# A change to a kernel

A Trainium2 kernel in Tile. Each change is traced through the code before it is run; then its result is given, and at the end why.

## The inputs

From the reference program:

~~~python
D_MODEL = 1024
BATCH = 1
SEQ = 256
DEPTH = 2
DEC_BATCH = 1
DEC_SEQ = 512
PAST_LEN = 128
EPS = 1e-6
NEG_INF = -1e30
Q_BLOCK = 128
CONV_CH = 256
CONV_WIDTH = 31
SGU_CH = 256
SGU_GROUPS = 4
SGU_CHUNK = 128
MLA_HEADS = 4
MLA_Q_RANK = 256
MLA_KV_RANK = 128
MLA_NOPE = 64
MLA_ROPE = 32
MLA_V = 64
MLA_THETA = 10000.0
DIL_GROUPS = ((128, 1), (512, 4), (2048, 16))
N_DIL = 3
DIL_HEADS = 4
DIL_HEAD_DIM = 64
ROPE_THETA = 500000.0
ROPE_DIMS = DIL_HEAD_DIM // 4
N_BRANCH = 4
D_FF = 2816
FFN_CONV_WIDTH = 3
N_A = 2 * CONV_CH
N_B = 2 * SGU_CH
N_C = MLA_Q_RANK + MLA_KV_RANK + MLA_ROPE
N_D = 3 * N_DIL * DIL_HEADS * DIL_HEAD_DIM
N_G = N_BRANCH * D_MODEL
N_IN = N_A + N_B + N_C + N_D + N_G
IN_SPLITS = (N_A, N_A + N_B, N_A + N_B + N_C, N_A + N_B + N_C + N_D)
kernel_name = 'hybrid_gated_encoder'
~~~

The reference program's inputs, by name, type and shape:

~~~text
x_prompt: float32 [1, 256, 1024]
x_sample: float32 [1, 512, 1024]
attn_norm: float32 [2, 1024]
w_in: float32 [2, 1024, 7840]
conv_w: float32 [2, 31, 256]
conv_b: float32 [2, 256]
conv_ln_g: float32 [2, 256]
conv_ln_b: float32 [2, 256]
conv_w_o: float32 [2, 256, 1024]
sgu_ln_g: float32 [2, 256]
sgu_ln_b: float32 [2, 256]
sgu_w_s: float32 [2, 4, 128, 128]
sgu_b_s: float32 [2, 4, 128]
sgu_w_o: float32 [2, 256, 1024]
mla_g_cq: float32 [2, 256]
mla_g_ckv: float32 [2, 128]
mla_w_uq: float32 [2, 256, 384]
mla_w_ukv: float32 [2, 128, 512]
mla_g_qn: float32 [2, 96]
mla_g_kn: float32 [2, 96]
mla_w_o: float32 [2, 256, 1024]
dil_g_qn: float32 [2, 64]
dil_g_kn: float32 [2, 64]
dil_w_o: float32 [2, 256, 1024]
w_out: float32 [2, 1024, 1024]
ffn_norm: float32 [2, 1024]
ffn_w_up: float32 [2, 1024, 5632]
ffn_conv_w: float32 [2, 3, 5632]
ffn_conv_b: float32 [2, 5632]
ffn_w_down: float32 [2, 2816, 1024]
~~~

## The kernel

This version passes the check below. Parts that the changes do not touch are left out, as marked.

~~~python
import math
from contextlib import ExitStack, contextmanager
import numpy as np
import concourse.bass as bass
import concourse.tile as tile
from concourse import mybir
F32 = mybir.dt.float32
F32R = mybir.dt.float32r
I32 = mybir.dt.int32
AF = mybir.ActivationFunctionType
ALU = mybir.AluOpType
AX = mybir.AxisListType
DEPTH = 2
EPS = 1e-6
BIG = 1e30
NS, NP = 512, 256
NT = NS + NP
SEQS = ((0, 4), (4, 2))
GATE_ORDER = (2, 1, 3, 0)
NFF = 22
FF_PLAIN = 3
HALF = NT // 2
FF_SEQ = (("u", 0), ("u", 1), ("u", 2), ("u", 3), ("u", 4), ("d", 0, 2), ("u", 5), ("u", 6), ("d", 2, 4), ("u", 7),
          ("u", 8), ("u", 9), ("u", 10), ("d", 6, 4), ("u", 11), ("u", 12), ("u", 13), ("u", 14), ("d", 10, 4),
          ("u", 15), ("u", 16), ("u", 17), ("u", 18), ("u", 19), ("d", 14, 2), ("u", 20), ("u", 21), ("d", 16, 2),
          ("d", 18, 4))
MC = {}
FC = {}
HC = {}
def _table(dst, items):
    o = 0
    for name, n in items:
        dst[name] = (o, n)
        o += n
    return o
N_MC = _table(MC, (("conv_w", 62), ("conv_b", 2), ("cln_g", 2), ("cln_b", 2), ("sgu_b", 4), ("gcq", 2), ("gckv", 1), ("mrow", 64), ("drow", 32), ("mcol", 2), ("dcol", 2)))
N_FC = _table(FC, (("an", 8), ("fn", 8), ("fw", 132), ("fb", 44)))
N_HC = _table(HC, (("ident", 128), ("qs", 1), ("m0", 256), ("m2s", 128), ("m1p", 128), ("m2p", 128),
                   ("dc0", 48), ("ds0", 48), ("dc1", 48), ("ds1", 48), ("mc", 96), ("ms", 96)))
N_HK = N_HC - 384
def fm_units(w):
    K, M = w.shape
    a = w.reshape(K // 512, 4, 128, M // 128, 128).transpose(3, 0, 2, 1, 4)
    return a.reshape(M // 128, K // 512, 128, 512)
def layer_units(i, l):
    w_in = i["w_in"][l]
    out = []
    def tok(w):
        for k in range(w.shape[0] // 128):
            out.append(w[128 * k:128 * k + 128])
    def pair(w):
        K, M = w.shape
        a = w.reshape(K // 256, 2, 128, M).transpose(0, 2, 1, 3).reshape(K // 256, 128, 2 * M)
        out.extend(a)
    zd = w_in[:, 1440:3744].reshape(1024, 3, 3, 256)
    tok(w_in[:, 1024:1440])
    fa = fm_units(w_in[:, 0:512])
    for m in (2, 0, 3, 1):
        out.extend(fa[m])
    for g in range(3):
        tok(np.concatenate([zd[:, 0, g], zd[:, 1, g]], axis=1))
        pair(zd[:, 2, g])
    tok(w_in[:, 512:1024])
    wo = (i["conv_w_o"][l], i["sgu_w_o"][l], i["mla_w_o"][l], i["dil_w_o"][l])
    for b in GATE_ORDER:
        fg = fm_units(w_in[:, 3744 + 1024 * b:3744 + 1024 * b + 1024])
        fo = wo[b].reshape(2, 128, 4, 2, 128).transpose(2, 1, 3, 0, 4).reshape(4, 128, 512)
        for m in range(8):
            out.extend(fg[m])
            if m % 2 == 0:
                out.append(fo[m // 2])
# ... lines 72 to 75 left out
    wd = i["ffn_w_down"][l]
    for step in FF_SEQ:
        j0 = step[1]
        if step[0] == "u":
# ... lines 80 to 88 left out
def rope_np(pos, dims, theta):
    inv = np.exp(np.float32(-math.log(theta)) * np.arange(0, dims, 2, dtype=np.float32) / np.float32(dims))
    ang = pos.astype(np.float32)[:, None] * inv.astype(np.float32)[None, :]
    return np.cos(ang).astype(np.float32), np.sin(ang).astype(np.float32)
def host_consts():
    c = np.zeros((128, N_HC), np.float32)
    def put(name, a):
        o, n = HC[name]
        c[:, o:o + n] = a.reshape(128, n)
# ... lines 98 to 121 left out
    def put(dst, tab, name, a):
        o, n = tab[name]
        dst[:, o:o + n] = np.broadcast_to(a, (128, n)) if a.ndim == 1 else a.reshape(128, n)
    def col(a):
        return a.reshape(-1, 128).T
# ... lines 127 to 152 left out
    def __init__(self, out, a, b=None, name=None, done=(), last=0):
        self.out, self.a, self.b, self.name = out, a, b, name
        self.done, self.last = done, last
def layer_feeds(l, n, loads):
    n_ff = sum(4 if x[0] == "u" else 2 * x[2] for x in FF_SEQ)
    out, late = [], []
    def load(u, add=None):
        loads.append((l, u, add))
        return len(loads) - 1
    def plain(u):
        k = load(u)
        return Feed("raw", k, done=(k,), last=k)
    out += [plain(u) for u in range(n - n_ff)]
    u = n - n_ff
    for step in FF_SEQ:
        if step[0] == "d" or step[1] < FF_PLAIN:
            c = 2 * step[2] if step[0] == "d" else 4
            new = [plain(u + i) for i in range(c)]
# ... lines 171 to 188 left out
    def __init__(self, net, n, w):
        self.net, self.n, self.w, self.have = net, n, w, []
    def __len__(self):
        return self.n * (512 // self.w)
    def __getitem__(self, k):
        per = 512 // self.w
        while len(self.have) <= k // per:
            self.have.append(self.net.unit())
        hi, lo = self.have[k // per]
        o = self.w * (k % per)
        return hi[:, o:o + self.w], lo[:, o:o + self.w]
class Net:
    WB = 9
    RB = 9
    SB = 3
    NW = 25
    T_HI = 3.0
    T_ADD = 5.0
    T_SUM = 0.7
    T_LO = 0.7
    NB = 24
    def __init__(self, ctx, tc, depth, widths, xin, wu, mcd, fcd, mud, hcd, out):
# ... lines 211 to 213 left out
        def pool(name, **kw):
            return ctx.enter_context(tc.tile_pool(name=name, bufs=1, **kw))
# ... lines 216 to 230 left out
    def h(self, name):
        o, n = HC[name]
        return self.hc[:, o:o + n] if o < N_HK else self.rc[:, o - N_HK:o - N_HK + n]
    def m(self, name):
        o, n = MC[name]
        return self.mct[:, o:o + n]
    def f(self, name):
        o, n = FC[name]
        return self.fct[:, o:o + n]
    @contextmanager
    def phase(self, name, ns, nmm):
        with self.tc.tile_pool(name=name, bufs=1) as self.pm, \
                self.tc.tile_pool(name=name + "ps", bufs=1, space=bass.MemoryType.PSUM) as self.pps:
            self.ns, self.nmm = ns, nmm
            yield
    def nm(self, s):
        self.n += 1
        return f"{s}_{self.n}"
    def mm_ps(self):
        return self.pps.tile([128, 1024], F32, tag="mm", name=self.nm("mm"), bufs=self.nmm)
    def ps(self, shape=(128, 512)):
        return self.pps.tile(list(shape), F32, tag="ps", name=self.nm("ps"), bufs=8 - 2 * self.nmm)
    def st(self, n):
        return self.pc.tile([128, n], F32, tag=f"st{(n + 7) // 8}", name=self.nm("st"), bufs=8)
    def b(self, shape=(128, NT), dt=F32):
        return self.ph.tile(list(shape), dt, tag="b", name=self.nm("b"), bufs=self.NB)
    def s(self, n=512):
        return self.pm.tile([128, n], F32, tag="s", name=self.nm("s"), bufs=self.ns)
    def q(self, us):
        self.now += us
        self.pump()
        self.step(self.now)
    def step(self, t):
# ... lines 264 to 270 left out
        if self.slow and self.slow[0][0] <= t:
# ... lines 272 to 274 left out
            except StopIteration:
                self.slow.pop(0)
                if self.slow:
                    self.slow[0][0] = self.now
    def go_fast(self, gen, delay=0.0):
        self.fast.append([self.now + delay, gen])
    def go(self, gen):
        e = [self.now, gen]
        self.slow.append(e)
        return e
    def drain_one(self):
        self.now = max(self.now, min(x[0] for x in self.fast))
        self.step(self.now)
    def drain(self, e=None):
        while (e in self.slow) if e is not None else (self.slow or self.fast):
            t = min([x[0] for x in self.fast] + [x[0] for x in self.slow[:1]])
            self.now = max(self.now, t)
            self.step(self.now)
# ... lines 293 to 307 left out
    def room(self, n, live=0):
        return 2 * (self.live + live) + len(self.raws) + len(self.sums) + n <= self.NW
    def w(self, n, name, dt=F32):
        return self.pw.tile([128, n], dt, tag="w", name=self.nm(name), bufs=self.NW)
    def load_raw(self, most=RB):
        while self.di < len(self.loads) and len(self.raws) < most and self.room(1, 1):
            l, i, add = self.loads[self.di]
            n = self.widths[i]
            raw = self.w(n, "raw")
            self.nc.sync.dma_start(out=raw, in_=self.wu[l, i, :, 0:n])
            self.raws[self.di] = raw
            self.t_raw[self.di] = self.now
            if add is not None:
                self.adds.append((self.now + self.T_HI, raw, self.wu[l, add, :, 0:n]))
                self.t_raw[self.di] += self.T_ADD
            self.di += 1
    def add_raw(self, t):
        while self.adds and self.adds[0][0] <= t:
            _, raw, src = self.adds.pop(0)
            self.nc.gpsimd.dma_start(out=raw, in_=src, accum_op=ALU.add)
    def can_sum(self):
        if self.fs >= len(self.feeds):
            return False
        f = self.feeds[self.fs]
        return f.last < self.di and not (f.out == "sum" and (len(self.sums) >= self.SB or not self.room(1)))
    def t_due(self):
        return self.t_raw[self.feeds[self.fs].last] + self.T_HI
# ... lines 335 to 348 left out
    def put_hi(self):
        raw = self.src[self.fh]
        self.live += 1
        hi = self.w(raw.shape[1], "whi", F32R)
        self.nc.scalar.copy(hi, raw)
        self.hi[self.fh] = hi
        self.t_hi[self.fh] = self.now
        self.fh += 1
    def put_lo(self):
        f = self.feeds[self.fl]
        raw, hi = self.src.pop(self.fl), self.hi.pop(self.fl)
        lo = self.w(raw.shape[1], "wlo", F32R)
        self.nc.vector.tensor_sub(lo, raw, hi.bitcast(F32))
        self.ready.append((hi, lo))
        for k in f.done:
            (self.sums if isinstance(k, str) else self.raws).pop(k)
        self.fl += 1
    def unit(self):
        while not self.ready:
            if self.fl < self.fh:
                self.put_lo()
            elif self.fh < self.fs:
                self.put_hi()
            else:
                self.load_raw()
                self.put_src()
        self.load_raw()
        return self.ready.pop(0)
    def units(self, n, w):
        return Units(self, n, w)
    def release(self):
        self.live -= 1
    def split(self, hi, lo, src, scale=1.0):
        nc = self.nc
        if isinstance(scale, float) and scale == 1.0:
            nc.scalar.copy(hi, src)
            nc.vector.tensor_sub(lo, src, hi.bitcast(F32))
        else:
            nc.scalar.activation(hi, src, AF.Identity, scale=scale)
            nc.vector.scalar_tensor_tensor(lo, src, scale, hi.bitcast(F32), op0=ALU.mult, op1=ALU.subtract)
    def fm(self, segs, wts, xs, rel=0, k0=0, more=False):
        nc = self.nc
        K = len(xs)
# ... lines 392 to 402 left out
    def halves(self, p):
        return ((p[:, 0:HALF], 0, HALF), (p[:, 512:512 + HALF], HALF, NT))
    def full(self, p):
        return ((p[:, 0:NS], 0, NS), (p[:, NS:NT], NS, NT))
    def tr(self, out, x):
        self.nc.tensor.transpose(out, x, self.ident)
    def tm(self, outs, wts, rel=0):
        nc = self.nc
        n = outs[0][0].shape[-1]
        for k in range(8):
            hh, hl = self.hs[k]
            wh, wl = wts[k]
            for ap, cols in outs:
                for i, (x, w) in enumerate(((hh, wh), (hh, wl), (hl, wh))):
                    nc.tensor.matmul(ap, x[:, cols], w, start=(k == 0 and i == 0), stop=(k == 7 and i == 2))
            if rel and k % rel == rel - 1:
                self.release()
            self.q(3 * n * len(outs) / 2400.0)
    def rsqrt(self, ms, n):
        r = self.st(n)
        self.nc.gpsimd.tensor_tensor(r, ms, self.mhalf[:, 0:n], op=ALU.pow)
        return r
    def norm_begin(self):
        t = self.pc.tile([128, NT], F32, tag="ssq", name=self.nm("ssq"))
        self.ssq = t
        self.rbc = t
        self.rt = {0: self.pc.tile([128, 8], F32, tag="rt0", name=self.nm("rt0"), bufs=2),
                   NS: self.pc.tile([128, 4], F32, tag="rt1", name=self.nm("rt1"), bufs=2)}
        self.xg = {0: [], NS: []}
        self.hs = [(self.ph.tile([128, NT], F32R, tag="hh", name=self.nm("hh"), bufs=8),
                    self.ph.tile([128, NT], F32R, tag="hl", name=self.nm("hl"), bufs=8)) for _ in range(8)]
    def x_gen(self, k, x, g, c0, c1):
# ... lines 435 to 445 left out
        if k:
            nc.gpsimd.tensor_add(self.ssq[:, c0:c1], self.ssq[:, c0:c1], t)
    def x_in(self, k, x, g, c0, c1):
        e = [self.now, self.x_gen(k, x, g, c0, c1)]
        self.xg[c0].append(e)
        e[0] += next(e[1])
        self.fast.append(e)
    def sq_gen(self, k, x, c0, c1):
        nc = self.nc
        if k == 0:
            nc.scalar.activation(self.ssq[:, c0:c1], x[:, c0:c1], AF.Square)
            yield 0.0
            return
        t = self.s(c1 - c0)
        nc.scalar.activation(t, x[:, c0:c1], AF.Square)
        yield 0.9
        nc.gpsimd.tensor_add(self.ssq[:, c0:c1], self.ssq[:, c0:c1], t)
    def sq_in(self, k, x, c0, c1):
        e = [self.now, self.sq_gen(k, x, c0, c1)]
        self.xg[c0].append(e)
        e[0] += next(e[1])
        self.fast.append(e)
    def hnorm_gen(self, c0, g):
# ... lines 469 to 487 left out
        yield 0.7
        cols = slice(c0, c0 + HALF)
        nc.scalar.copy(self.rbc[:, cols], bc[:, 0:HALF])
        del bc
        yield 0.5
        late = None
        for k in range(8):
            h = self.xs[k][:, cols]
            nc.vector.scalar_tensor_tensor(h, h, g[:, k:k + 1], self.rbc[:, cols], op0=ALU.mult, op1=ALU.mult)
            late = self.split_late(late, self.hs[k][0][:, cols], self.hs[k][1][:, cols], h)
            yield 1.1
        self.split_late(late)
    def hnorm(self, c0, delay, g):
        e = [self.now + delay, None, 0]
        e[1] = self.hnorm_gen(c0, g)
        self.nrm[c0] = e
        self.fast.append(e)
    def split_late(self, late, hi=None, lo=None, src=None):
        if hi is not None:
            self.nc.scalar.copy(hi, src)
        if late is not None:
            self.nc.vector.tensor_sub(late[1], late[2], late[0].bitcast(F32))
        return hi, lo, src
# ... lines 511 to 538 left out
    def t3_gen(self):
        late = None
        b = slice(HALF, NT)
        for k in range(4):
            late = self.split_late(late, self.hs[k][0][:, b], self.hs[k][1][:, b], self.xs[k][:, b])
            self.tx["T3"].append(tuple(t[:, b] for t in self.hs[k]))
            yield 0.8
        self.split_late(late)
        self.xs = None
    def run_out(self, e, n=None):
        if any(x is e for x in self.fast):
            for dt in e[1]:
                if n is not None and e[2] >= n:
                    e[0] = self.now + dt
                    return
            self.fast = [x for x in self.fast if x is not e]
    def x_done(self, c0):
        for e in self.xg[c0]:
            self.run_out(e)
        self.xg[c0] = []
    def norm_gen(self, c0, dil, after, e):
        nc = self.nc
        n = 4 if c0 == 0 else 2
        self.x_done(c0)
        cols = [slice(c0 + 128 * t, c0 + 128 * t + 128) for t in range(n)]
        if dil:
            cols += [slice(c0 + t, c0 + 128 * n, n) for t in range(n)]
        stp = self.ps()
        for i, c in enumerate(cols):
            nc.tensor.matmul(stp[:, i:i + 1], self.ssq[:, c], self.ones[:, 0:1], start=True, stop=True)
        w = len(cols)
# ... lines 570 to 583 left out
    def norm(self, c0, dil, delay, after=5.5):
        e = [self.now + delay, None, 0]
        e[1] = self.norm_gen(c0, dil, after, e)
        self.nrm[c0] = e
        self.fast.append(e)
    def finish(self, c0, n=None):
        e = self.nrm.get(c0)
        if e and not (n is not None and e[2] >= n):
            self.run_out(e, n)
    def r_of(self, g, t):
        r, n, i = (self.rt[0], 4, t) if t < 4 else (self.rt[NS], 2, t - 4)
        i += n * int(g > 0)
        return r[:, i:i + 1]
    def bin_tiles(self):
        return [(self.b(dt=F32R), self.b(dt=F32R)) for _ in range(2)]
    def to_bin(self, b, src, t, scale=1.0):
        nc = self.nc
        p = self.ps([128, 2, 128])
        for f in range(2):
            self.tr(p[:, f, :], src[:, 128 * f:128 * f + 128])
        for f in range(2):
            self.split(b[f][0][:, 128 * t:128 * t + 128], b[f][1][:, 128 * t:128 * t + 128], p[:, f, :], scale)
    def rope_tables(self, dst, cos, sin, row, n, sc):
        nc = self.nc
        r = row.rearrange("p (a h n) -> p a h n", a=2, h=2)
        nc.vector.tensor_scalar_mul(r[:, 0], r[:, 0], sc)
        for i, tb in enumerate((cos, sin)):
            for a in range(2):
                for h in range(2):
                    nc.vector.tensor_mul(dst[:, i, :, a, n * h:n * h + n], tb.rearrange("p (t n) -> p t n", t=6),
                                         r[:, a, h].unsqueeze(1).broadcast_to([128, 6, n]))
    def rope(self, eng, r, tab, t, nt, n):
        nc = self.nc
        shp = [128, 2 * nt, 4, 2 * n]
        w = self.pm.tile(shp, F32, tag="rt", name=self.nm("rt"), bufs=1)
        c, sn = (tab[:, i, t:t + nt].rearrange("p t a n -> p (t a) n").unsqueeze(2).broadcast_to(shp)
                 for i in range(2))
        eng.tensor_mul(w, r, sn)
        eng.tensor_mul(r, r, c)
        eng.tensor_sub(r[:, :, :, 0:n], r[:, :, :, 0:n], w[:, :, :, n:2 * n])
        eng.tensor_add(r[:, :, :, n:2 * n], r[:, :, :, n:2 * n], w[:, :, :, 0:n])
    def pipe(self, jobs, w):
        n = len(jobs)
        for i in range(n + 2):
            for group in (((0, 0), (6, 2)), ((1, 0), (3, 1)), ((2, 0), (4, 1), (5, 2))):
                for f, back in group:
                    j = i - back - int(f == 6)
                    if 0 <= j < n:
                        jobs[j][f]()
                yield w / 3.0
        for j in (n - 1,):
            jobs[j][6]()
# ... lines 636 to 655 left out
    def mla_sums(self, t, c):
        nc = self.nc
        j = self.s(256)
        nc.scalar.activation(j, c[:, 0:256], AF.Square, accum_out=self.css[:, t:t + 1])
        nc.scalar.activation(j[:, 0:128], c[:, 256:384], AF.Square, accum_out=self.css[:, 6 + t:7 + t])
        nc.scalar.activation(j[:, 128:160], c[:, 384:416], AF.Square, accum_out=self.kr[:, t:t + 1])
        yield 0.0
    def mla(self):
# ... lines 664 to 669 left out
        wuq, wuk = self.b(), self.b((128, 512))
        nc.sync.dma_start(out=wuq, in_=self.mud[self.l, :, 0:768])
        nc.sync.dma_start(out=wuk, in_=self.mud[self.l, :, 768:1280])
        tab = self.b((128, 2, 6, 2, 32))
        self.rope_tables(tab, self.h("mc"), self.h("ms"), self.m("mrow"), 16, -(96.0 ** -0.5))
# ... lines 675 to 693 left out
        held = []
        for t in range(8):
# ... lines 696 to 701 left out
            if t >= 6:
                continue
            cols = slice(128 * t, 128 * t + 128)
            pq, pk = self.ps(), self.ps()
            for k in range(2):
                nc.tensor.matmul(pq[:, 0:384], cT[k][:, cols], wuq[:, 384 * k:384 * k + 384], start=(k == 0),
                                 stop=(k == 1))
            nc.tensor.matmul(pk, cT[2][:, cols], wuk, start=True, stop=True)
            yield 0.3
            qk.append(self.b())
            d = qk[t].rearrange("p (a h d) -> p a h d", a=2, h=4)
            nc.gpsimd.tensor_copy(d[:, 1, :, 64:96], self.cz[t][:, 384:416].unsqueeze(1).broadcast_to([128, 4, 32]))
            ss = self.st(8)
            sq1, sq2 = self.s(384), self.s(256)
# ... lines 716 to 751 left out
    def mla_job(self, t0, n, t, hh, qkT, v, b, sh):
        nc = self.nc
        S = 128 * n
        e = {}
        def score():
            e["sc"] = sc = self.ps()
            nc.tensor.matmul(sc[:, 0:S], qkT[hh][:, 128 * t:128 * t + 128], qkT[4 + hh][:, 128 * t0:128 * t0 + S],
                             start=True, stop=True)
        def low():
            e["mn"] = mn = self.st(1)
            nc.vector.tensor_reduce(mn, e["sc"][:, 0:S], axis=AX.X, op=ALU.min)
        def expo():
            e["P"] = P = self.s(S)
            if hh == 0:
                sh["l"] = self.st(4)
            nc.scalar.activation(P, e.pop("sc")[:, 0:S], AF.Exp, bias=e["mn"], scale=-1.0,
                                 accum_out=sh["l"][:, hh:hh + 1])
        def turn():
            P = e.pop("P")
            e["pt"] = pt = self.ps()
            for kb in range(n):
                self.tr(pt[:, 128 * kb:128 * kb + 128], P[:, 128 * kb:128 * kb + 128])
        def copy():
            e["PT"] = PT = self.s(S)
            pt = e.pop("pt")
            if hh % 2:
                nc.scalar.copy(PT, pt[:, 0:S])
            else:
                nc.vector.tensor_copy(PT, pt[:, 0:S])
        def value():
            if hh == 0:
                sh["po"] = self.ps((128, 4, 64))
            PT = e.pop("PT")
            for kb in range(n):
                nc.tensor.matmul(sh["po"][:, hh, :], PT[:, 128 * kb:128 * kb + 128],
                                 v[(t0 + kb) // 3][:, (t0 + kb) % 3, 64 * hh:64 * hh + 64], start=(kb == 0),
                                 stop=(kb == n - 1))
        def done():
            if hh == 3:
                r = self.st(4)
                nc.vector.reciprocal(r, sh["l"])
                mo = self.pm.tile([128, 256], F32, tag="mo", name=self.nm("mo"), bufs=2)
                nc.vector.tensor_mul(mo.rearrange("p (h d) -> p h d", h=4), sh["po"],
                                     r.unsqueeze(2).broadcast_to([128, 4, 64]))
                sh.clear()
                self.go_fast(self.late_bin(b, mo, t), 1.0)
        return score, low, expo, turn, copy, value, done
    def late_bin(self, b, o, t, scale=1.0):
        self.to_bin(b, o, t, scale)
        yield 0.0
    def dcols(self, g, t):
        if g == 0:
            return slice(128 * t, 128 * t + 128)
        if t < 4:
            return slice(t, NS, 4)
        return slice(NS + t - 4, NT, 2)
    def dil_proj(self, g):
# ... lines 809 to 812 left out
        for t in range(0, 6, 2):
            p = self.mm_ps()
            ss = self.st(16)
            ds = []
            zs = [p[:, 0:512], p[:, 512:1024]]
            self.tm([(zs[x], self.dcols(g, t + x)) for x in range(2)], us, rel=int(t == 4))
            for x in range(2):
                r = self.r_of(g, t + x)
                sq = self.s()
                nc.scalar.activation(sq, zs[x], AF.Square, scale=r)
                d = self.b((128, 512))
                nc.scalar.activation(d, zs[x], AF.Identity, scale=r)
                ds.append(d)
                self.go_fast(self.dil_sum(sq, ss[:, 8 * x:8 * x + 8]), 0.8 + 0.6 * x)
            self.go_fast(self.dil_norm(g, t, ds, ss, qT, kT), 2.0)
        us = self.units(4, 256)
        v = [self.b((128, 3, 256)) for _ in range(2)]
# ... lines 830 to 836 left out
    def dil_tables(self):
        nc = self.nc
        dr = self.st(32)
        nc.vector.tensor_copy(dr, self.m("drow"))
        self.rope_tables(self.dtab[:, 0], self.h("dc0"), self.h("ds0"), self.m("drow"), 8, -0.125)
        self.rope_tables(self.dtab[:, 1], self.h("dc1"), self.h("ds1"), dr, 8, -0.125)
        dcol = self.m("dcol")
        nc.vector.tensor_mul(dcol[:, 0:1], dcol[:, 0:1], self.h("qs")[:, 0:1])
        yield 0.0
    def dil_sum(self, sq, dst):
        self.nc.vector.tensor_reduce(dst, sq.rearrange("p (h d) -> p h d", h=8), axis=AX.X, op=ALU.add)
        yield 0.0
    def dil_norm(self, g, t, ds, ss, qT, kT):
# ... lines 850 to 855 left out
        for x in range(2):
            d = ds[x].rearrange("p a h d -> p (a h) d")
            nc.vector.tensor_mul(d, d, r[:, 8 * x:8 * x + 8].unsqueeze(2).broadcast_to([128, 8, 64]))
            self.rope(nc.gpsimd, ds[x][:, :, :, 0:16], self.dtab[:, int(g > 0)], t + x, 1, 8)
            ds[x] = d
        yield 6.5
        dcol = self.m("dcol")
        for x in range(2):
            q = self.ps([128, 4, 128])
            for i in range(4):
                self.tr(q[:, i, :], ds[x][:, 2 * i:2 * i + 2, :])
            cols = slice(128 * (t + x), 128 * (t + x) + 128)
            for i in range(2):
                nc.scalar.activation(qT[i][:, cols], q[:, i, :], AF.Identity, scale=dcol[:, 0:1])
                nc.vector.tensor_scalar_mul(kT[i][:, cols], q[:, 2 + i, :], dcol[:, 1:2])
            yield 1.5
    def dil_attn(self, g, qT, kT, v):
        nc = self.nc
        vs = []
        if g == 0:
# ... lines 876 to 879 left out
            for t0, n in SEQS:
                for i in range(n + 1):
                    if i == 0:
                        nc.sync.dma_start(out=blk[o][0:64], in_=v[t0 // 3][0:64, t0 % 3, :])
                    else:
                        t = t0 + i - 1
                        nc.sync.dma_start(out=blk[o + i][0:64], in_=v[t // 3][64:128, t % 3, :])
                        if i < n:
                            t += 1
                            nc.sync.dma_start(out=blk[o + i][64:128], in_=v[t // 3][0:64, t % 3, :])
                vs.append(blk[o:o + n + 1])
                o += n + 1
# ... lines 892 to 900 left out
    def dil_job(self, g, si, t0, n, i0, nt, par, qT, kT, v, vs, sh):
        nc = self.nc
        if g == 0:
            lo, hi = max(0, 128 * i0 - 64), min(128 * n, 128 * i0 + 192)
            mk = self.h("m0")[:, lo - 128 * i0 + 64:hi - 128 * i0 + 64]
            W = hi - lo
# ... lines 907 to 909 left out
        else:
            mk = self.h("m0")[:, 64:192] if (g, si) == (1, 0) else self.h(f"m{g}" + "sp"[si])
            W = 128
# ... lines 913 to 915 left out
        def score():
            if par == 0:
                sh["ot"] = ot = self.pm.tile([128, nt, 264], F32, tag="ot", name=self.nm("ot"), bufs=3)
                sh["ol"] = ot[:, :, 256:260].rearrange("p t (h q) -> p t h q", q=2)
                sh["om"] = ot[:, :, 260:264].rearrange("p t (h q) -> p t h q", q=2)
            e["sc"] = sc = self.ps([128, nt, 2, 256 // nt])
            for x, (t, k0) in enumerate(ts):
                for y in range(2):
                    nc.tensor.matmul(sc[:, x, y, 0:W], qT[y][rr, 128 * t:128 * t + 128], kT[y][rr, k0:k0 + W],
                                     start=True, stop=True)
        def low():
            e["P"] = P = self.s(nt * 2 * W).rearrange("p (a w) -> p a w", a=nt * 2)
            nc.vector.tensor_add(P, e.pop("sc")[:, :, :, 0:W].rearrange("p t h w -> p (t h) w"),
                                 mk.unsqueeze(1).broadcast_to([128, nt * 2, W]))
            nc.vector.tensor_reduce(sh["om"][:, :, :, par], P.rearrange("p (t h) w -> p t h w", t=nt), axis=AX.X,
                                    op=ALU.min)
        def expo():
            P = e["P"]
            for x in range(nt):
                for y in range(2):
                    nc.scalar.activation(P[:, 2 * x + y, :], P[:, 2 * x + y, :], AF.Exp,
                                         bias=sh["om"][:, x, y, par:par + 1], scale=-1.0,
                                         accum_out=sh["ol"][:, x, y, par:par + 1])
        def turn():
            P = e.pop("P")
            e["pt"] = pt = self.ps([128, 4, 128])
            if g == 0:
                for y in range(2):
                    for z, (a, c, _) in enumerate(blocks):
                        self.tr(pt[0:c - a, 2 * z + y, :], P[:, y, a:c])
            else:
                for y in range(4):
                    self.tr(pt[:, y, :], P[:, y, :])
        def copy():
            pt = e.pop("pt")
            e["PT"] = PT = self.s().rearrange("p (a q) -> p a q", a=4)
            if W == 192:
                for z, (a, c, _) in enumerate(blocks):
                    nc.vector.tensor_copy(PT[0:c - a, 2 * z:2 * z + 2, :], pt[0:c - a, 2 * z:2 * z + 2, :])
            else:
                nc.vector.tensor_copy(PT, pt)
        def value():
            PT = e.pop("PT")
# ... lines 959 to 971 left out
        def done():
            if par == 1:
                ot = sh["ot"]
                nc.scalar.copy(ot[:, :, 0:256].rearrange("p t (h d) -> p t h d", d=64), sh["po"])
                self.go_fast(self.dil_store(g, [t for t, _ in ts], ot), 1.0)
                sh.clear()
        return score, low, expo, turn, copy, value, done
    def dil_store(self, g, ts, ot):
        for x, t in enumerate(ts):
            self.nc.sync.dma_start(out=self.do[g, self.dcols(g, t), :], in_=ot[:, x, :])
        yield 0.0
    def dil_merge(self):
# ... lines 984 to 986 left out
        def load(t):
            mg, stt = self.b((128, 3, 256)), self.st(24)
            src = self.do[:, 128 * t:128 * t + 128, :].rearrange("g p c -> p g c")
            nc.sync.dma_start(out=mg, in_=src[:, :, 0:256])
            nc.sync.dma_start(out=stt.rearrange("p (g c) -> p g c", g=3), in_=src[:, :, 256:264])
            return mg, stt.rearrange("p (g c) -> p g c", g=3)
        cur = load(0)
        yield 3.0
        for t in range(6):
# ... lines 996 to 1009 left out
            L = self.st(4)
# ... lines 1011 to 1018 left out
            o = mg[:, 0, :]
            nc.gpsimd.tensor_add(o, o, mg[:, 1, :])
            nc.gpsimd.tensor_add(o, o, mg[:, 2, :])
            yield 5.5
            self.to_bin(b, o, t)
# ... lines 1024 to 1039 left out
    def conv_glu(self, hc, t, pa):
        self.nc.vector.scalar_tensor_tensor(hc, t, 1.0, pa[:, 0:NT], op0=ALU.add, op1=ALU.mult)
        self.nc.gpsimd.tensor_mul(hc, hc, self.rbc)
    def conv_post(self, hc):
        nc = self.nc
# ... lines 1045 to 1088 left out
        for t0, n in SEQS:
            S = 128 * n
            cols = slice(128 * t0, 128 * (t0 + n))
            for f in range(2):
                p = self.ps()
# ... lines 1094 to 1101 left out
                nc.vector.scalar_tensor_tensor(y, th, 1.0, y, op0=ALU.add, op1=ALU.mult)
                self.split(b[f][0][:, cols], b[f][1][:, cols], y, 0.5)
                yield 1.0
    def sgu(self):
        us = self.units(8, 512)
        self.bins[1] = b = self.bin_tiles()
        self.sln, self.ws = self.b((128, 512)), self.b((128, 512))
        self.nc.sync.dma_start(out=self.sln, in_=self.mud[self.l, :, 1280:1792])
        self.nc.sync.dma_start(out=self.ws, in_=self.mud[self.l, :, 1792:2304])
        for t in range(0, 6, 2):
            p = self.mm_ps()
            self.tm([(p[:, 512 * x:512 * x + 512], slice(128 * (t + x), 128 * (t + x) + 128)) for x in range(2)], us,
                    rel=int(t == 4))
            U, V = self.b((128, 2, 256)), self.b((128, 2, 256))
            for x in range(2):
                self.go_fast(self.sgu_tile(t + x, p[:, 512 * x:512 * x + 512], U[:, x], V[:, x]), 2.0 * x)
            self.go_fast(self.sgu_mix(t, U, V, b), 9.0)
    def sgu_tile(self, t, p, u, v):
        nc = self.nc
# ... lines 1121 to 1143 left out
    def sgu_mix(self, t, U, V, b):
        nc = self.nc
        for i, f in enumerate((nc.gpsimd.tensor_mul, nc.gpsimd.tensor_add)):
            f(V, V, self.sln[:, 256 * i:256 * i + 256].unsqueeze(1).broadcast_to([128, 2, 256]))
        yield 4.0
# ... lines 1149 to 1154 left out
        nc.vector.tensor_add(y.rearrange("p (x g d) -> p x g d", x=2, g=4), po.rearrange("p x (g d) -> p x g d", g=4),
                             self.m("sgu_b").unsqueeze(1).unsqueeze(3).broadcast_to([128, 2, 4, 64]))
        nc.gpsimd.tensor_mul(y, y, U.rearrange("p x d -> p (x d)"))
        yield 4.5
        for x in range(2):
            self.to_bin(b, y[:, 256 * x:256 * x + 256], t + x, 0.5)
            yield 0.5
    def gating(self, bi, first, last):
        nc = self.nc
        b = self.bins[bi]
        for m in range(8):
            p = self.mm_ps()
            self.fm(self.full(p), self.units(2, 128), self.hs, rel=4)
            if m % 2 == 0:
                wo = self.units(1, 128)
            t = self.b()
            nc.vector.tensor_mul(t, p[:, 0:NT], self.rbc)
            nc.scalar.activation(t, t, AF.Tanh, scale=0.5)
            ys = self.ps(), self.ps((128, 256))
            segs = ((ys[0], 0, NS), (ys[1], NS, NT))
            self.fm(segs, wo, b, rel=2 * (m % 2), k0=2 * (m % 2))
            for y, c0, c1 in segs:
                nc.vector.scalar_tensor_tensor(t[:, c0:c1], t[:, c0:c1], 1.0, y, op0=ALU.add, op1=ALU.mult)
            if first:
                self.acc.append(t)
                continue
            a = self.acc[m]
            nc.gpsimd.tensor_add(a, a, t)
            if last:
                hi, lo = self.b(dt=F32R), self.b(dt=F32R)
                self.mg.append((hi, lo))
                self.go_fast(self.late_split(hi, lo, a), 2.0)
                self.acc[m] = None
        self.bins[bi] = None
    def late_split(self, hi, lo, a):
        nc = self.nc
        nc.scalar.activation(hi, a, AF.Identity, scale=0.5)
        yield 1.2
        nc.vector.scalar_tensor_tensor(lo, a, 0.5, hi.bitcast(F32), op0=ALU.mult, op1=ALU.subtract)
        yield 0.0
    def x_update(self, ps, x, m, g, c0, c1):
        self.nc.vector.tensor_add(x[:, c0:c1], x[:, c0:c1], ps)
        for a, b in ((0, NS), (NS, NT)):
            if c0 <= a and b <= c1:
                self.x_in(m, x, g, a, b)
    LAG = 4
    def add_x(self, p, x, m):
        self.nc.vector.tensor_add(x.rearrange("p (a c) -> p a c", a=2), x.rearrange("p (a c) -> p a c", a=2),
                                  p.rearrange("p (a c) -> p a c", a=2)[:, :, 0:HALF])
    def save_x(self, m, x, c0, c1):
        self.nc.sync.dma_start(out=self.xsp[m, :, c0:c1], in_=x[:, c0:c1])
        yield 0.0
    def proj_out(self):
        nc = self.nc
        self.xs = []
        self.norm_begin()
        self.xg = {0: [], HALF: []}
        src = self.xin if self.l == 0 else self.xsp
        for m in range(8):
            x = self.b()
            nc.sync.dma_start(out=x, in_=src[m])
            self.xs.append(x)
        for m in range(8 - self.LAG):
            p = self.mm_ps()
            self.fm(self.halves(p), self.units(2, 128), self.mg, rel=4)
            self.add_x(p, self.xs[m], m)
            self.sq_in(m, self.xs[m], 0, HALF)
            self.sq_in(m, self.xs[m], HALF, NT)
            self.go_fast(self.save_x(m, self.xs[m], 0, NT), 2.0)
        jobs = [(m, self.units(2, 128)) for m in range(8 - self.LAG, 8)]
        for c0 in (0, HALF):
            for i, (m, us) in enumerate(jobs):
                pp = self.ps()[:, 0:HALF]
                self.fm(((pp, c0, c0 + HALF),), us, self.mg, 4 if c0 else 0)
                x = self.xs[m][:, c0:c0 + HALF]
                nc.vector.tensor_add(x, x, pp)
                self.sq_in(m, self.xs[m], c0, c0 + HALF)
                self.go_fast(self.save_x(m, self.xs[m], c0, c0 + HALF), 1.5)
            self.hnorm(c0, 3.0, self.f("fn"))
    def lagged(self, jobs, g, fin):
        self.drain()
        for c0, c1 in ((0, NS), (NS, NT)):
            n = 0 if c0 else 3
            ps = [self.ps() for _ in range(n)]
            k = len(jobs[0][2]) - 1
            for (m, us, xx, x, rel), p in zip(jobs, ps):
                self.fm(((p[:, 0:c1 - c0], c0, c1),), us, xx[:k])
            for i, (m, us, xx, x, rel) in enumerate(jobs):
                if i < n:
                    p = ps[i]
                    self.fm(((p[:, 0:c1 - c0], c0, c1),), us, xx[k:], k0=k, more=True)
                    ps[i] = None
                else:
                    p = self.ps()
                    self.fm(((p[:, 0:c1 - c0], c0, c1),), us, xx, rel if c0 else 0)
                self.x_update(p[:, 0:c1 - c0], x, m, g, c0, c1)
                fin(m, x, c0, c1)
            self.norm(c0, True, 4.5)
    def ffn_conv(self, u, z, col, c0, c1):
        nc = self.nc
        w = self.f("fw")
        n = c1 - c0
        nc.vector.scalar_tensor_tensor(u[:, c0 + 1:c1], z[:, 0:n - 1], w[:, 3 * col:3 * col + 1], u[:, c0 + 1:c1],
                                       op0=ALU.mult, op1=ALU.add)
        nc.vector.scalar_tensor_tensor(u[:, c0:c1 - 1], z[:, 1:n], w[:, 3 * col + 2:3 * col + 3], u[:, c0:c1 - 1],
                                       op0=ALU.mult, op1=ALU.add)
    def ffn_mid(self, u, z, col):
        self.nc.scalar.activation(u, z, AF.Identity, scale=self.f("fw")[:, 3 * col + 1:3 * col + 2],
                                  bias=self.f("fb")[:, col:col + 1])
    def ffn_u(self, u, z, col):
        self.ffn_mid(u, z, col)
        yield 1.3
        for c0, c1 in ((0, NS), (NS, NT)):
            self.ffn_conv(u, z[:, c0:c1], col, c0, c1)
    def plain_half(self, z, c0, w, rel=0):
        p = self.ps()
        self.fm(((p[:, 0:HALF], c0, c0 + HALF),), w, self.hs, rel)
        self.nc.scalar.copy(z[:, c0:c0 + HALF], p[:, 0:HALF])
    def ffn_plain(self):
        cols = [c + j for j in range(FF_PLAIN) for c in (0, NFF)]
        n = 3
        wts = [self.units(2, 128) for _ in cols]
        zs = [self.b() for _ in cols[:4]] + [self.y() for _ in cols[4:]]
        self.finish(0)
        for w, z in zip(wts[:n], zs):
            self.plain_half(z, 0, w)
        self.finish(HALF)
        e = [self.now, self.t_gen()]
        self.fast.append(e)
        for w, z in zip(wts[:n], zs):
            self.plain_half(z, HALF, w, 4)
        for w, z in zip(wts[n:], zs[n:]):
            self.plain_half(z, HALF, w)
            if w is wts[-1]:
                self.run_out(e)
                e = [self.now, self.t3_gen()]
                self.fast.append(e)
            self.plain_half(z, 0, w, 4)
        self.run_out(e)
        for j in range(FF_PLAIN):
            self.go_fast(self.ffn_block(j, *zs[2 * j:2 * j + 2]), 1.0 + 9.0 * j)
    def y(self):
        return self.pm.tile([128, NT], F32, tag="y", name=self.nm("y"), bufs=3)
    def ffn_block(self, j, z1, z2):
        u = []
        for z, col in ((z1, j), (z2, NFF + j)):
            u.append(self.s(NT))
            yield from self.ffn_u(u[-1], z, col)
            yield 2.5
        yield from self.ffn_glu(*u, z2, *self.ffn_g(j))
    def ffn_g(self, j):
        self.gs[j] = self.b(dt=F32R), self.b(dt=F32R)
        return self.gs[j]
    def ffn_seven(self, j):
        nc = self.nc
        a, b = slice(0, HALF), slice(HALF, NT)
        one = lambda x: [tuple(t[:, x] for t in h) for h in self.hs]
        b11, b21, b22 = one(a)[0:4], one(a)[4:8], one(b)[4:8]
        z1, z2 = self.s(NT), self.s(NT)
        def prod(p, xs, more=False):
            self.fm(((p[:, 0:HALF], 0, HALF),), self.units(1, 128), xs, 4, more=more)
        X = self.ps()
        prod(X, b11)
        nc.scalar.copy(z1[:, a], X[:, 0:HALF])
        Z = self.ps()
        prod(Z, self.tx["T1"])
        nc.scalar.activation(z2[:, b], Z[:, 0:HALF], AF.Identity, scale=-1.0)
        self.ffn_rest()
        prod(X, self.tx["T2"], True)
        nc.scalar.copy(z1[:, b], X[:, 0:HALF])
        Y = self.ps()
        prod(Y, b21)
        nc.vector.tensor_add(z1[:, a], z1[:, a], Y[:, 0:HALF])
        del Y
        prod(Z, b22, True)
        nc.vector.tensor_add(z1[:, b], z1[:, b], Z[:, 0:HALF])
        del Z
        prod(X, self.tx["T3"], True)
        nc.vector.tensor_sub(z2[:, b], z2[:, b], X[:, 0:HALF])
        u1 = self.s(NT)
        self.go_fast(self.ffn_u(u1, z1, j), 0.5)
        self.rest = (j, X, z2, u1)
    def ffn_rest(self):
        if self.rest is None:
            return
        j, X, z2, u1 = self.rest
        self.rest = None
        self.fm(((X[:, 0:HALF], 0, HALF),), self.units(1, 128), self.tx["T4"], 4, more=True)
        self.nc.scalar.activation(z2[:, 0:HALF], X[:, 0:HALF], AF.Identity, scale=-1.0)
        self.go_fast(self.ffn_last(j, u1, z2), 0.5)
    def ffn_last(self, j, u1, z2):
        u2 = self.s(NT)
        yield from self.ffn_u(u2, z2, NFF + j)
        yield 2.0
        yield from self.ffn_glu(u1, u2, z2, *self.ffn_g(j))
    def ffn_glu(self, a, b, t, hi, lo):
        nc = self.nc
        nc.scalar.activation(t, a, AF.Tanh, scale=0.5)
        yield 1.2
        nc.vector.scalar_tensor_tensor(t, t, 1.0, a, op0=ALU.add, op1=ALU.mult)
        nc.gpsimd.tensor_mul(t, t, b)
        yield 3.0
        nc.scalar.activation(hi, t, AF.Identity, scale=0.5)
        yield 1.2
        nc.vector.scalar_tensor_tensor(lo, t, 0.5, hi.bitcast(F32), op0=ALU.mult, op1=ALU.subtract)
        yield 0.0
    def ffn(self):
# ... lines 1362 to 1365 left out
        def add(m, y):
            nc.gpsimd.dma_start(out=self.xsp[m], in_=y, accum_op=ALU.add)
            yield 0.0
        self.ffn_plain()
        for step in FF_SEQ[FF_PLAIN:]:
            j0 = step[1]
            if step[0] == "u":
# ... lines 1373 to 1377 left out
            xs = [gs.pop(j) for j in range(j0, j0 + n)]
            if step != FF_SEQ[-1]:
                for m in range(8):
                    p = self.mm_ps()
# ... lines 1382 to 1384 left out
                    self.fm(self.full(p), us, xs, n * int(o + n == 4), o)
                    y = self.b() if step == FF_SEQ[-2] and m else self.y()
                    nc.scalar.copy(y, p[:, 0:NT])
                    self.go_fast(add(m, y), 1.0)
                    self.ffn_rest()
                continue
# ... lines 1391 to 1394 left out
            for m in range(8):
                x = self.b()
                nc.sync.dma_start(out=x, in_=self.xsp[m])
                xx.append(x)
            if last_l:
# ... lines 1400 to 1403 left out
                for m, w in enumerate(wts):
# ... lines 1405 to 1411 left out
                    if m < 6:
                        nc.vector.tensor_add(xx[m], xx[m], p[:, 0:NT])
                        nc.sync.dma_start(out=self.out[m], in_=xx[m])
                        continue
                    for c0, c1 in ((0, NS), (NS, NT)):
                        p = self.ps()
                        self.fm(((p[:, 0:c1 - c0], c0, c1),), w, xs, 4 * int(c0 > 0))
                        nc.vector.tensor_add(xx[m][:, c0:c1], xx[m][:, c0:c1], p[:, 0:c1 - c0])
                        nc.sync.dma_start(out=self.out[m, :, c0:c1], in_=xx[m][:, c0:c1])
                continue
            jobs = [(m, self.units(1, 128), xs, xx[m], 4) for m in range(8)]
            self.norm_begin()
            self.lagged(jobs, self.nan, lambda m, x, c0, c1: nc.sync.dma_start(out=self.xsp[m, :, c0:c1], in_=x[:, c0:c1]))
    def load_fc(self, l):
        fct = self.pc.tile([128, N_FC], F32, tag="fc", name=self.nm("fc"), bufs=2)
        self.nc.sync.dma_start(out=fct, in_=self.fcd[l])
        return fct
    def run(self):
        nc, tc = self.nc, self.tc
        self.xsp = self.pd.tile([8, 128, NT], F32, tag="xsp", name="xsp", bufs=1)
        self.hc = self.pc.tile([128, N_HK], F32, tag="hc", name="hc")
        self.ident = self.h("ident")
        self.ones = self.pc.tile([128, 128], F32, tag="ones", name="ones")
        self.mhalf = self.pc.tile([128, 16], F32, tag="mhalf", name="mhalf")
        nc.vector.memset(self.ones, 1.0)
        nc.vector.memset(self.mhalf, -0.5)
        with self.phase("first", 4, 2):
# ... lines 1439 to 1444 left out
            def load():
                d = next(ds, None)
                if d:
                    nc.sync.dma_start(out=d[0], in_=d[1])
            load()
            for k in range(5):
# ... lines 1451 to 1453 left out
            for c0, c1 in ((0, NS), (NS, NT)):
# ... lines 1455 to 1464 left out
                self.norm(c0, True, 30.0, 11.0)
            nc.sync.dma_start(out=self.hc[:, 128:N_HK], in_=self.hcd[:, 128:N_HK])
        for l in range(self.depth):
            self.l = l
# ... lines 1469 to 1479 left out
    def mixer(self):
        nc, pm = self.nc, self.pm
        self.mct = pm.tile([128, N_MC], F32, tag="mc", name=self.nm("mc"))
        nc.sync.dma_start(out=self.mct, in_=self.mcd[self.l])
        self.do = self.pd.tile([3, NT, 264], F32, tag="do", name=self.nm("do"), bufs=2)
        self.rc = self.b((128, 384))
        nc.sync.dma_start(out=self.rc, in_=self.hcd[:, N_HK:N_HC])
        self.dtab = pm.tile([128, 2, 2, 6, 2, 16], F32, tag="dtab", name=self.nm("dtab"))
        self.bins = [None] * 4
        self.acc, self.mg = [], []
        self.mla_proj()
        ec = self.go(self.mla())
        self.go_fast(self.dil_tables(), 14.0)
        hc = self.conv_proj()
        ed = ec
# ... lines 1495 to 1510 left out
def build(tc, depth, widths, xin, wu, mcd, fcd, mud, hcd, out):
    with ExitStack() as ctx:
        net = Net(ctx, tc, depth, widths, xin, wu, mcd, fcd, mud, hcd, out)
        with tc.manual_schedule():
            net.run()
# ... lines 1516 to 1533 left out
def kernel(**inputs):
    import concourse.bacc as _bacc
    from concourse.bass_utils import run_bass_kernel_spmd as _run
    nc = _bacc.Bacc("TRN2", target_bir_lowering=False, num_devices=1)
    widths, arrays = pack(inputs)
    args = [nc.dram_tensor(n, a.shape, F32, kind="ExternalInput").ap() for n, a in arrays.items()]
    out = nc.dram_tensor("out", (8, 128, NT), F32, kind="ExternalOutput").ap()
    with tile.TileContext(nc) as tc:
        build(tc, DEPTH, widths, *args, out)
    r = _run(nc, [arrays], core_ids=[0])
    y = np.asarray(r.results[0]["out"]).reshape(1024, NT).T
    return np.ascontiguousarray(y[NS:])[None], np.ascontiguousarray(y[:NS])[None]
~~~

## The check

Each version is built for the chip and then run in the instruction-level simulator with its race detector on. The run must end, and the outputs must be finite and agree with the reference within bounds. A version can fail by a data race, a semaphore race, a deadlock, NaN or inf, wrong values, a read of memory that it has not written, or a refusal by the build. The simulator fills memory that was never written with NaN and refuses most reads of bytes that still belong to an earlier tile. Tile gives a tile its slot at its first write; tiles of one tag take their slots in the order in which the code first writes them, while other ready work may be reordered; a deadlock over slots is found when the kernel is built.

## Change 1, to the kernel above

~~~diff
--- before.py
+++ after.py
@@ -18,12 +18,11 @@
 SEQS = ((0, 4), (4, 2))
 GATE_ORDER = (2, 1, 3, 0)
 NFF = 22
-FF_PLAIN = 3
+FF_PLAIN = 2
 HALF = NT // 2
-FF_SEQ = (("u", 0), ("u", 1), ("u", 2), ("u", 3), ("u", 4), ("d", 0, 2), ("u", 5), ("u", 6), ("d", 2, 4), ("u", 7),
-          ("u", 8), ("u", 9), ("u", 10), ("d", 6, 4), ("u", 11), ("u", 12), ("u", 13), ("u", 14), ("d", 10, 4),
-          ("u", 15), ("u", 16), ("u", 17), ("u", 18), ("u", 19), ("d", 14, 2), ("u", 20), ("u", 21), ("d", 16, 2),
-          ("d", 18, 4))
+FF_SEQ = (("u", 0), ("u", 1), ("u", 2), ("u", 3), ("u", 4), ("d", 0, 4), ("u", 5), ("u", 6), ("u", 7), ("u", 8),
+          ("d", 4, 4), ("u", 9), ("u", 10), ("u", 11), ("u", 12), ("d", 8, 4), ("u", 13), ("u", 14), ("u", 15),
+          ("u", 16), ("d", 12, 4), ("u", 17), ("u", 18), ("u", 19), ("u", 20), ("u", 21), ("d", 16, 2), ("d", 18, 4))
 MC = {}
 FC = {}
 HC = {}
@@ -1202,7 +1201,7 @@
         self.nc.vector.tensor_add(x.rearrange("p (a c) -> p a c", a=2), x.rearrange("p (a c) -> p a c", a=2),
                                   p.rearrange("p (a c) -> p a c", a=2)[:, :, 0:HALF])
     def save_x(self, m, x, c0, c1):
-        self.nc.sync.dma_start(out=self.xsp[m, :, c0:c1], in_=x[:, c0:c1])
+        self.nc.gpsimd.dma_start(out=self.xsp[m, :, c0:c1], in_=x[:, c0:c1])
         yield 0.0
     def proj_out(self):
         nc = self.nc
@@ -1274,7 +1273,7 @@
         cols = [c + j for j in range(FF_PLAIN) for c in (0, NFF)]
         n = 3
         wts = [self.units(2, 128) for _ in cols]
-        zs = [self.b() for _ in cols[:4]] + [self.y() for _ in cols[4:]]
+        zs = [self.b() for _ in cols]
         self.finish(0)
         for w, z in zip(wts[:n], zs):
             self.plain_half(z, 0, w)
@@ -1289,16 +1288,17 @@
                 self.run_out(e)
                 e = [self.now, self.t3_gen()]
                 self.fast.append(e)
+                self.go_fast(self.ffn_block(0, *zs[0:2]), 1.0)
             self.plain_half(z, 0, w, 4)
         self.run_out(e)
-        for j in range(FF_PLAIN):
-            self.go_fast(self.ffn_block(j, *zs[2 * j:2 * j + 2]), 1.0 + 9.0 * j)
+        for j in range(1, FF_PLAIN):
+            self.go_fast(self.ffn_block(j, *zs[2 * j:2 * j + 2]), 12.0 * j)
     def y(self):
         return self.pm.tile([128, NT], F32, tag="y", name=self.nm("y"), bufs=3)
     def ffn_block(self, j, z1, z2):
         u = []
         for z, col in ((z1, j), (z2, NFF + j)):
-            u.append(self.s(NT))
+            u.append(self.y())
             yield from self.ffn_u(u[-1], z, col)
             yield 2.5
         yield from self.ffn_glu(*u, z2, *self.ffn_g(j))
~~~

### Trace

1. The hunks, in order.
   (a) `FF_PLAIN` goes from 3 to 2. `FF_SEQ` regroups the down steps to (0,4), (4,4), (8,4), (12,4), (16,2), (18,4). Touched: unit order, feeds, tag "w", the lifetime of `gs` on tag "b".
   (b) `save_x` moves its store to `xsp` from `nc.sync` to `nc.gpsimd`.
   (c) `zs` becomes four `b()` tiles, with no `y()`.
   (d) Block 0 is queued inside the third loop at +1.0; later blocks are queued at `12.0 * j`.
   (e) `ffn_block` takes its u tiles from tag "y" (3 slots) instead of tag "s".

2. Does the new sequence cover every block? The u entries run 0..21 without a gap, 22 of them. The down widths are 4+4+4+4+2+4 = 22 and their starts 0, 4, 8, 12, 16, 18 abut. `n_ff` = 88 + 44 = 132, as before. `FF_SEQ[FF_PLAIN:]` begins at ("u", 2), and `ffn_plain` handles 0 and 1, so nothing is done twice.

3. Do units match their consumption? `cols` = [0, 22, 1, 23] with `units(2, 128)` each takes 8 units; `layer_feeds` makes 4 plain units for each of two u steps, also 8. A down step has `c = 2 * step[2]`: 8 units for n=4, one per m, and 4 units for n=2, one per two m. The call `n * int(o + n == 4), o` fits both. The passing sequence already uses both widths.
   A block's seventh product is taken by `ffn_rest`, either after the next block's second product or after m=0 of a down step. Each down step follows a u step, except (18,4) after (16,2), as before. The bodies in `layer_units` and `layer_feeds` are partly left out; their tests are not guessed at.

4. Are the gated tiles there when a down step pops them? The lines just before `gs.pop` are left out, so the lag is compared instead. Step (0,4) follows u4 and needs block 3, whose last product is issued after u4's second product. Five products of 4·3·384/2400 = 1.92 us follow, 9.6 us. `ffn_last` needs 0.5+1.3+2.0+1.2+3.0+1.2 = 9.2 us. So on that clock block 3's last write is issued before u4 ends. Steps (4,4), (8,4) and (12,4) follow u8, u12 and u16 and need 7, 11 and 15: the same lag of one block. At the tail, (16,2) after u21 and then (18,4) is unchanged.

5. Tag "b", 24 slots. How `t_gen` stores its T tiles is left out. If T1, T2 and T4 were 12 such tiles, then in `ffn_plain` 8 (xs) + 4 (zs) + 12 = 24; `zs` had four `b()` before too, so this is not raised. Block 0's `ffn_g` comes at 1.0+1.3+2.5+1.3+2.5 = 8.6 us after its queueing, while `run_out(e)` after the last half product forces `self.xs = None` at about 3.84 us. So the eight xs go first.
   Pairs in `gs`: at (0,4), blocks 0..3 plus 4, five pairs; at (4,4), 4..8, five; at (12,4), 12..16, five; at (16,2), 16..21, six. The old sequence also reached six at (14,2) and (16,2). No peak grows.

6. Does block 0 start before its inputs are whole? With n=3 the first loop writes columns 0..383 of `zs[0..2]` and the second writes 384..767. The third loop has one trip, for `zs[3]`, and `go_fast(self.ffn_block(0, *zs[0:2]), 1.0)` stands in it. Both inputs are complete in issue order, and they are separate tiles from `zs[3]`. Closed.

7. In that trip, does `t3_gen` overwrite columns still to be read? It writes `self.hs[k][0][:, b]` for k 0..3, columns HALF..NT. The last product on those columns is `plain_half(z, HALF, w)`, issued before `t3_gen` is queued. The following `plain_half(z, 0, w, 4)` reads columns 0..383 only. `run_out(e)` on `t_gen` still comes before it, and `wts[-1]` is the only element of the loop, so the branch is taken. Closed by the disjoint column slices.

8. Tag "y": four u tiles over three slots. Could block 1's second u wait for a slot that block 0 gives back only later in issue order? Let T0 be the queueing of block 0. It starts at T0+1.0 and its waits sum to 1.3+2.5+1.3+2.5+1.2+3.0+1.2 = 13.0, so it ends near T0+14. The remaining half product costs 8·3·384/2400 = 3.84 us, so block 1 is queued at T0+3.84 for T0+15.84. Its first u can take the third slot; its second is first written at about T0+15.84+3.8 = T0+19.6. The margin is 5.6 us. The clock advances by about 0.48 us per k, so seven late wakes cost near 3.4 us if delays are counted from the late time. The body of `step` is partly left out, but the margin survives either reading.

9. Other users of "y": the down steps. Block 1 ends near T0+29. The first down step follows u2, u3 and u4, about 6·1.92 + 7·1.92 + 7·1.92 = 38 us after T0+3.84, thus near T0+42. By then both blocks' u tiles are gone. Tag "s" only loses users. The width of "y" is NT, which is what `ffn_u` needs, so nothing goes out of bounds.

10. `save_x` on gpsimd: does the store race with other accesses of `xsp`? The store is plain float32, from SBUF to DRAM, so it is legal there. The Trainium skill's DMA page states that two DMAs through one engine or queue are not ordered, and that an accumulate must wait for the earlier DMA's semaphore. Here the later `dma_start(out=self.xsp[m], in_=y, accum_op=ALU.add)` comes from the same issuer. `xsp` is a pool tile, so Tile records the write-after-write and emits the wait for the DMA's completion. Successive down steps already accumulate into the same `xsp[m]` from gpsimd and need that same tracked edge.
    Reads of `xsp` in `proj_out` for layer 1 precede the store and feed x, so they are ordered through x as well. The in-place `scalar_tensor_tensor(h, h, ...)` in `hnorm_gen` writes x after the store is issued or before it.

11. That last clause of step 10 needs correcting, since "before" would store normalised data. The saves wait 1.5 or 2.0 us and `hnorm` waits 3.0 us after the last one is queued; its multiplies come later still. Each save is thus issued first, and Tile holds the overwrite until the store has read. The engine change moves no issue time.

12. Values: block 2 now takes the seven-product path used by blocks 3..21. It reads `tx` and `hs` after `run_out(e)` has issued all of them. Its rounding is that of the other blocks, and down sums only change grouping.

13. Weighing: no fault was followed to a failure. The riskiest new access is the fourth "y" tile, whose slot depends on block 0 ending first; `12.0 * j` closes it with several microseconds to spare. Next is the gpsimd store before the accumulate, closed by tracking on `xsp`. What remains is in left-out bodies. The forecast is that the version passes.

Verdict before the run: it passes the check (chance of passing: 82 in 100).

### Result

The version passed the check. It also gave the right result on a Trainium2 chip.

## Why change 1 passed

A near version deadlocked:

~~~text
DeadlockException: Deadlock detected!
Tile s_1537_8485 (needed by I-8486, InstActivation from kernel.py::1261) is waiting for a slot of tag 's' of pool 'ffn0' (bufs=6); all of that tag's slots are held by s_1495_8265, s_1520_8397, s_1521_8398, s_1522_8399, s_1524_8405, s_1531_8453.
If the tiles on a line above must be live at the same time, raise bufs= for their tag or give some of them another tag.
  line 1541, in kernel: with tile.TileContext(nc) as tc:
~~~

From that version to this one:

~~~diff
--- before.py
+++ after.py
@@ -1299,5 +1299,5 @@
         u = []
         for z, col in ((z1, j), (z2, NFF + j)):
-            u.append(self.s(NT))
+            u.append(self.y())
             yield from self.ffn_u(u[-1], z, col)
             yield 2.5
~~~

The change could most easily have broken on the slots of the u tiles. `u.append(self.y())` keeps it right.

The near version had `u.append(self.s(NT))`. Its message names tag `s` of `ffn0` (bufs=6), needed by an InstActivation. The tile is likely the u2 that `ffn_last` takes for block 2 and writes through `ffn_mid`. On the printed delays, seven `s` tiles meet there:
- block 1's two u tiles
- block 2's z2, u1 and u2
- block 3's z1 and z2

The message's six holders fit the other six. Block 2's z2 is read by the activation that waits. The tanh, multiply and later products that would free the rest come later in program order, behind the waiting activation on its engine or dependent on work behind it, so nothing frees a slot.

With `y`, block 1's pair leaves `s`, and five remain. Tag `y` has three slots. Block 0 last reads its u tiles about 9.8 us after being queued, and block 1's second u is written near 19.6.

The rule is in the code and the message: under `tc.manual_schedule()`, when every slot of a tag is held, at least one holder must be freed by instructions that neither stand behind the waiter on its engine nor depend on it or on work behind it there.

The kernel before the change has the `s` line too, with `1.0 + 9.0 * j`. Its slot count is set in left-out lines, so what protected it is not shown.

The trace in hindsight. Step 8 decided it: it counts the three `y` slots and finds block 0 finished first; its sums recount correctly. Step 9 only notes that tag "s" loses users, so the near version's seven-against-six was not counted. Its "Tag "s" only loses users" is also false: block 2, now in `ffn_seven`, takes z1 and z2 from `s`, where `ffn_plain` had given it `y` tiles.

Step 4 is false: "Five products of 4·3·384/2400 = 1.92 us follow, 9.6 us." After `ffn_rest`, `ffn_seven` issues four: T2, b21, b22, T3, or 7.68 us. That is under the 9.2 us needed, so block 3's last write is not shown to be issued before u4 ends. What covers it is not in the printed lines; the pass settles that doubt.

Step 5's T-tile count is a guess on left-out `t_gen`; step 3 rests partly on left-out feed lines.

To carry over. When queued generators are re-timed or moved to another tag under `tc.manual_schedule()`, list every tile of that tag live at each first write, the partly finished neighbouring block included, and check that some holder's last reader neither stands behind the write that waits on its engine nor depends on it or on work behind it there.
